# A change to a kernel

A Trainium2 kernel in Tile. Each change is traced through the code before it is run; then its result is given, and at the end why.

## The inputs

From the reference program:

~~~python
D_MODEL = 1024
BATCH = 1
SEQ = 256
DEPTH = 2
GRID_W = 64
CTX_LEN = 256
N_HEADS = 8
N_KV_HEADS = 2
HEAD_DIM = 128
Q_PER_KV = N_HEADS // N_KV_HEADS
ROPE_THETA = 10000.0
Q_BLOCK = 128
GLA_HEADS = 4
GLA_DK = D_MODEL // 2 // GLA_HEADS
GLA_DV = D_MODEL // GLA_HEADS
GLA_RANK = 16
GLA_TAU = 16.0
GLA_CHUNK = 64
CONV_CH = D_MODEL
CONV_WIDTH = 31
D_FF = -(-8 * D_MODEL // (3 * 256)) * 256
ALPHA = (2.0 * DEPTH) ** 0.25
BETA = (8.0 * DEPTH) ** -0.25
NORM_EPS = 1e-6
ATT_Q = N_HEADS * HEAD_DIM
ATT_KV = N_KV_HEADS * HEAD_DIM
GLA_K = GLA_HEADS * GLA_DK
GLA_V = GLA_HEADS * GLA_DV
N_BRANCH = 3
MEM_SPLITS = (ATT_KV, ATT_KV, GLA_K, GLA_V, 2 * GLA_RANK)
REST_SPLITS = (ATT_Q, GLA_K, GLA_V, 2 * CONV_CH, N_BRANCH * D_MODEL)
MEM_COLS = sum(MEM_SPLITS)
IN_COLS = MEM_COLS + sum(REST_SPLITS)
kernel_name = 'hybrid_gla_conformer_gqa_diffusion_trunk'
_drawn_inputs = setup_inputs
def setup_inputs(seed: int = 0) -> dict:
    key = jax.random.key(seed)
    ks = jax.random.split(key, 27)
    def nrm(i, shape, scale):
        return jax.random.normal(ks[i], shape, jnp.float32) * scale
    D = D_MODEL
    L = DEPTH
    return {
        'x': nrm(0, (BATCH, SEQ, D), 1.0),
        'c': nrm(1, (BATCH, D), 1.0),
        'ctx': nrm(2, (BATCH, CTX_LEN, D), 1.0),
        'c_ctx': nrm(3, (D,), 1.0),
        'w_ada': nrm(4, (L, D, 6 * D), 0.3 * D ** -0.5),
        'b_ada': nrm(5, (L, 6 * D), 0.02),
        'w_in': nrm(6, (L, D, IN_COLS), D ** -0.5),
        'q_norm': 1.0 + nrm(7, (L, HEAD_DIM), 0.02),
        'k_norm': 1.0 + nrm(8, (L, HEAD_DIM), 0.02),
        'w_att_o': nrm(9, (L, ATT_Q, D), ATT_Q ** -0.5),
        'gla_w_a2': nrm(10, (L, 2, GLA_RANK, GLA_K), GLA_RANK ** -0.5),
        'gla_b_a': nrm(11, (L, 2, GLA_K), 0.5),
        'gla_norm': 1.0 + nrm(12, (L, GLA_DV), 0.02),
        'w_gla_o': nrm(13, (L, GLA_V, D), GLA_V ** -0.5),
        'conv_w_dw': nrm(14, (L, CONV_WIDTH, 1, CONV_CH), CONV_WIDTH ** -0.5),
        'conv_b_dw': nrm(15, (L, CONV_CH), 0.02),
        'conv_ln_g': 1.0 + nrm(16, (L, CONV_CH), 0.02),
        'conv_ln_b': nrm(17, (L, CONV_CH), 0.02),
        'w_conv_o': nrm(18, (L, CONV_CH, D), CONV_CH ** -0.5),
        'w_out': nrm(19, (L, D, D), BETA * D ** -0.5),
        'ln1_g': 1.0 + nrm(20, (L, D), 0.02),
        'ln1_b': nrm(21, (L, D), 0.02),
        'w_ff_gate': nrm(22, (L, D, D_FF), D ** -0.5),
        'w_ff_up': nrm(23, (L, D, D_FF), D ** -0.5),
        'w_ff_down': nrm(24, (L, D_FF, D), BETA * D_FF ** -0.5),
        'ln2_g': 1.0 + nrm(25, (L, D), 0.02),
        'ln2_b': nrm(26, (L, D), 0.02),
    }
def setup_inputs(seed=0):
    import zlib
    import numpy as np
    out = dict(_drawn_inputs(seed))
    spreads = {}
    factors = {'ctx': 8.0,
     'c_ctx': 8.0,
     'b_ada': 6.691,
     'q_norm': 8.0,
     'k_norm': 8.0,
     'w_att_o': 7.242,
     'gla_w_a2': 8.0,
     'gla_b_a': 8.0,
     'gla_norm': 28.108,
     'conv_b_dw': 8.0,
     'conv_ln_g': 29.324,
     'conv_ln_b': 28.357}
    for name, (base, spread) in spreads.items():
        noise = np.random.default_rng([zlib.crc32(name.encode()), seed]).standard_normal(out[name].shape)
        drawn = base * np.exp(spread * noise) if base else spread * noise
        out[name] = jnp.asarray(drawn.astype(out[name].dtype))
    for name, factor in factors.items():
        out[name] = (out[name] * factor).astype(out[name].dtype)
    return out
~~~

## The kernel

This version passes the check below. Parts that the changes do not touch are left out, as marked.

~~~python
import math
import numpy as np
import concourse.bacc as bacc
import concourse.bass as bass
import concourse.tile as tile
from concourse import mybir
from concourse.bass_utils import run_bass_kernel_spmd
from concourse.masks import make_identity
F32 = mybir.dt.float32
F32R = mybir.dt.float32r
U8 = mybir.dt.uint8
BF16 = mybir.dt.bfloat16
AF = mybir.ActivationFunctionType
ALU = mybir.AluOpType
AX = mybir.AxisListType
DEPTH = 2
D = 1024
KC = 8
NH = 8
HD = 128
GH = 4
CW = 31
DFF = 2816
FC = DFF // 128
ALPHA = (2.0 * DEPTH) ** 0.25
EPS = 1e-6
QSCALE = 128 ** -0.5
CONV_LAG = (2500, 2500)
EVAC = 800
LATE = 40
NX_GLU, NX_FF = 2, 3
LEVELS = (1, 2, 4, 8, 16, 32, 64)
OFF = {1: 0, 2: 256, 4: 384, 8: 448, 16: 480, 32: 496, 64: 504, 128: 508}
NSUM = 510
FM_KG, FM_QG, FM_R, FM_GA, FM_GG, FM_GATE = 0, 4, 8, 16, 24, 32
C_TAP, C_CB, C_CG, C_CBETA, C_BA, C_GN, C_QN, C_KN, C_M1, C_M2, NCOL = 0, 248, 256, 264, 272, 280, 282, 283, 284, 285, 286
def cap(t, off, dims):
    a = t[:]
    return bass.AP(tensor=a.tensor, offset=a.offset + off, ap=[list(a.ap[0])] + [list(d) for d in dims])
def win(y, sel, off):
    return cap(y, sel.start * 271 + off, [[271, sel.stop - sel.start], [1, 256]])
class Trunk:
    BUFS = dict(hl=32, y=8, qt=8, kv=2, g=6, raw=5, whi=3, wlo=2, t4=4, tA=2, tB=4, pt=2, S=3, h1=3, sm=10, sa=8, sg=6, st=4,
                mc=4, cacc=1, jk=1)
    def __init__(self, nc, tc, I, O, pool, psum, cpool):
        self.nc, self.tc, self.I, self.O = nc, tc, I, O
        self.pool, self.psum, self.cpool = pool, psum, cpool
        self.n = 0
        self.fenced = self.lastmm = None
        self.bg = []
        self.ahead = 30
    def nm(self, s):
        self.n += 1
        return f"{s}_{self.n}"
    def T(self, tag, shape, dt=F32, name=None):
        return self.pool.tile(shape, dt, tag=tag, bufs=self.BUFS[tag], name=self.nm(name or tag))
    def pair(self, tag="hl"):
        return self.T(tag, [128, 512], F32R, name="hi"), self.T(tag, [128, 512], F32R, name="lo")
    def PS(self, tag, shape=(128, 512)):
        return self.psum.tile(list(shape), F32, tag=tag, bufs=dict(mm=4, tr=2, sd=2)[tag], name=self.nm(tag))
    def step(self, n=1):
        for _ in range(n):
            for g in self.bg[:2]:
                try:
                    next(g)
                except StopIteration:
                    self.bg.remove(g)
    def rstd(self, out, in_, mul, add, n, tag="sm"):
        nc = self.nc
        t = self.T(tag, [128, 4])
        if mul is None:
            nc.gpsimd.tensor_scalar(out=t[:, :n], in0=in_, scalar1=add, scalar2=None, op0=ALU.add)
        else:
            nc.gpsimd.tensor_scalar(out=t[:, :n], in0=in_, scalar1=mul, scalar2=add, op0=ALU.mult, op1=ALU.add)
        nc.gpsimd.tensor_tensor(out=out, in0=t[:, :n], in1=self.mhalf.to_broadcast([128, n]), op=ALU.pow)
    def split(self, hi, lo, src, eng=None):
        nc = self.nc
        nc.scalar.activation(out=hi, in_=src, func=AF.Copy)
        (eng or nc.vector).tensor_tensor(out=lo, in0=src, in1=hi.bitcast(F32), op=ALU.subtract)
    def wload(self, src, n=1024):
        nc, tc = self.nc, self.tc
        with tc.high_priority(offset=self.ahead):
            raw = self.T("raw", [128, 1024])
            nc.sync.dma_start(out=raw[:, :n], in_=src)
            hi = self.T("whi", [128, 1024], F32R)
            lo = self.T("wlo", [128, 1024], F32R)
            self.split(hi[:, :n], lo[:, :n], raw[:, :n])
        return hi, lo
    def wload_hl(self, src):
        nc = self.nc
        with self.tc.high_priority(offset=self.ahead):
            raw = self.T("raw", [128, 1024])
            nc.sync.dma_start(out=raw, in_=src)
            his, los = [], []
            for kk in range(2):
                hi, lo = self.pair()
                self.split(hi, lo, raw[:, kk * 512:(kk + 1) * 512])
                his.append(hi)
                los.append(lo)
        return his, los
    def evac(self):
        return self.tc.high_priority(offset=EVAC)
    def after(self, i, name):
        self.tc.add_manual_dep(i.ins, name, mybir.DependencyInfo(
            mybir.DependencyClass.NoSync, mybir.DependencyReason.DATA), reason="order")
    def mm(self, *a, **k):
        i = self.nc.tensor.matmul(*a, **k)
        if self.fenced is not None:
            self.after(i, self.fenced)
            self.fenced = None
        self.lastmm = i.ins.name
    def fence(self):
        self.fenced = self.lastmm
    def mm3(self, ps, w, xs, first, last):
        (wh, wl), (xh, xl) = w, xs
        mm = self.mm
        mm(ps, wh, xh, start=first, stop=False)
        mm(ps, wh, xl, start=False, stop=False)
        mm(ps, wl, xh, start=False, stop=last)
    def fm(self, src, ps, mov, m=128):
        hi, lo = self.wload(src, KC * m)
        for k in range(KC):
            s = slice(k * m, (k + 1) * m)
            self.mm3(ps, (hi[:, s], lo[:, s]), mov[k], k == 0, k == KC - 1)
    def tm(self, srcs, stat, tiles, tail, done, pre=None, ncol=512, deep=False):
        pss = [self.PS("mm") for _ in tiles]
        nk = 2 * len(srcs)
        mm = self.mm
        def part(i, t, j, hi, lo):
            o = pss[i][:, :ncol]
            for kk in range(2):
                k = 2 * j + kk
                s = slice(kk * ncol, (kk + 1) * ncol)
                wh, wl = (hi[kk], lo[kk]) if deep and j >= len(srcs) - tail else (hi[:, s], lo[:, s])
                xh, xl = stat(t, k)
                mm(o, xh, wh, start=(k == 0), stop=False)
                mm(o, xh, wl, start=False, stop=False)
                mm(o, xl, wh, start=False, stop=(k == nk - 1))
        for j in range(len(srcs) - tail):
            if pre:
                pre(j)
# ... lines 142 to 145 left out
        ws = []
        for j in range(len(srcs) - tail, len(srcs)):
            if pre:
                pre(j)
            ws.append(self.wload_hl(srcs[j]) if deep else self.wload(srcs[j], 2 * ncol))
        for i, t in enumerate(tiles):
            for j, (hi, lo) in enumerate(ws):
                part(i, t, len(srcs) - tail + j, hi, lo)
            done(i, t, pss[i])
            if i < tail:
                self.step()
    def consts(self):
        nc, I, cp = self.nc, self.I, self.cpool
        def C(name, shape, dt=F32):
            return cp.tile(shape, dt, name=name)
        self.xin = []
        self.ident = C("ident", [128, 128])
        make_identity(nc, self.ident)
        self.mhalf = C("mhalf", [128, 1])
        nc.vector.memset(self.mhalf, -0.5)
        self.onecol = C("onecol", [128, 1])
        nc.vector.memset(self.onecol, 1.0 / D)
        self.onesD = C("onesD", [128, 128])
        nc.vector.memset(self.onesD, 1.0 / D)
        self.sel = C("sel", [128, 2])
        for g in range(2):
            nc.vector.tensor_reduce(out=self.sel[:, g:g + 1], in_=self.ident[:, 16 * g:128:32], op=ALU.add, axis=AX.X)
        self.sc = C("sc", [128, KC, 32])
        self.masks = C("masks", [128, len(LEVELS), 128], U8)
    def load_consts(self):
        nc, I = self.nc, self.I
        mf = self.T("t4", [128, len(LEVELS), 128], name="mf")
        nc.sync.dma_start(out=mf, in_=I["masks"])
        nc.vector.tensor_copy(self.masks, mf)
    def layer_consts(self, l):
        nc, I = self.nc, self.I
        cols = self.cpool.tile([128, NCOL], F32, tag="cols", bufs=1, name=self.nm("cols"))
        nc.sync.dma_start(out=cols, in_=I["cols"][l])
        for a, n in ((C_TAP, 8 * CW), (C_CG, 16), (C_GN, 2)):
            nc.vector.tensor_scalar(out=cols[:, a:a + n], in0=cols[:, a:a + n], scalar1=0.5, scalar2=None,
                                    op0=ALU.mult)
        self.col = cols
        qk = self.T("h1", [128, 2, 128], name="qk")
        nc.sync.dma_start(out=qk, in_=I["qknorm"][l].unsqueeze(0).to_broadcast([128, 2, 128]))
        cs = self.T("t4", [128, 2, 2, 128], name="cs")
        nc.sync.dma_start(out=cs, in_=I["cossin"])
        rope = self.T("t4", [128, 2, 2, 2, 128], name="rope")
        self.rope = [rope[:, i] for i in range(2)]
        for w in range(2):
            for t in range(2):
                nc.gpsimd.tensor_tensor(out=self.rope[w][:, t], in0=cs[:, t],
                                        in1=qk[:, w:w + 1, :].to_broadcast([128, 2, 128]), op=ALU.mult)
    def silu_c(self):
        nc = self.nc
        c = self.T("tB", [128, KC, 32])
        nc.sync.dma_start(out=c, in_=self.I["cc"])
        t = self.T("tB", [128, KC, 32])
        nc.scalar.activation(out=t, in_=c, func=AF.Tanh, scale=0.5)
        nc.vector.tensor_scalar(out=t, in0=t, scalar1=0.5, scalar2=0.5, op0=ALU.mult, op1=ALU.add)
        nc.vector.tensor_tensor(out=self.sc, in0=t, in1=c, op=ALU.mult)
    def ada_head(self, l, res):
        nc, I = self.nc, self.I
        b = self.T("mc", [128, 2, 2, KC], name="b0")
        nc.sync.dma_start(out=b, in_=I["b0"][l])
        nc.vector.tensor_scalar(out=b[:, :, 1, :], in0=b[:, :, 1, :], scalar1=1.0, scalar2=None, op0=ALU.add)
        mc = self.T("mc", [128, 32], name="modcol")
        res[(l, 0)] = mc
        for j in range(4):
            ps = self.PS("sd")
            for i in range(4):
                if l == 0 and j % 2:
                    raw = [self.T("qt", [128, 512], name="ada") for _ in range(2)]
                    for kk in range(2):
                        nc.sync.dma_start(out=raw[kk], in_=I["w_ada0"][l, j, i][:, kk * 512:(kk + 1) * 512])
                else:
                    raw = self.T("raw" if l else "t4", [128, 1024], name="ada")
                    nc.sync.dma_start(out=raw, in_=I["w_ada0"][l, j, i])
                    raw = [raw[:, :512], raw[:, 512:]]
                for kk in range(2):
                    k = 2 * i + kk
                    g = k % 4
                    nc.tensor.matmul(ps[32 * g:32 * g + 32, :], self.sc[:, k, :], raw[kk],
                                     start=(k < 4), stop=(k >= 4))
                yield
            m = self.T("cacc", [128, 512], name="m")
            nc.vector.tensor_copy(m, ps)
            tr = self.PS("tr", (128, 8))
            for t in range(4):
                nc.tensor.matmul(tr[:, 2 * t:2 * t + 2], m[:, t * 128:(t + 1) * 128], self.sel, start=True, stop=True)
            nc.vector.tensor_tensor(out=mc.rearrange("p (s h k) -> p s h k", s=2, h=2)[:, :, :, 2 * j:2 * j + 2],
                                    in0=tr.rearrange("p (h t s) -> p s h t", h=2, t=2),
                                    in1=b[:, :, :, 2 * j:2 * j + 2], op=ALU.add)
            yield
    def ada_gen(self, l, r, res):
        nc, I = self.nc, self.I
        ps = self.PS("mm")
        for k in range(KC):
            for hf in range(2):
# ... lines 244 to 258 left out
        mc = self.T("mc", [128, 32], name="modcol")
# ... lines 260 to 273 left out
    def stats(self, st):
        nc = self.nc
        mv = self.T("sm", [128, 2])
        nc.vector.bn_aggr(out=mv, in_=st)
        rs = self.T("sm", [128, 1])
        self.rstd(rs, mv[:, 1:2], None, EPS, 1)
        return mv, rs
# ... lines 281 to 320 left out
    def roped(self, x, c, tab, n, eng):
        eng.tensor_tensor(out=c, in0=x, in1=tab[:, 0:1, :].to_broadcast([128, n, 128]), op=ALU.mult)
        eng.tensor_tensor(out=x, in0=x, in1=tab[:, 1:2, :].to_broadcast([128, n, 128]), op=ALU.mult)
        sw = x.rearrange("p n (i two) -> p n i two", two=2)
        cw = c.rearrange("p n (i two) -> p n i two", two=2)
        eng.tensor_tensor(out=cw, in0=cw, in1=sw[:, :, :, ::-1], op=ALU.add)
    def q_proc(self, t, n, ps, rope):
        nc = self.nc
        ss = self.T("sm", [128, 4])
        sc = self.cpool.tile([128, 4], F32, tag="qsc", bufs=16, name=self.nm("qsc"))
# ... lines 331 to 348 left out
    def attend(self, st, n, oa, ntok):
# ... lines 350 to 353 left out
        P = {}
# ... lines 355 to 371 left out
        def values(hh, tt):
            h = 4 * n + hh
            t = 2 * st + tt
            p = P.pop((hh, tt))
            tr = self.PS("tr", (128, 4, 128))
            for c in range(nkc):
                nc.tensor.transpose(tr[:, c, :], p[:, c * 128:(c + 1) * 128], self.ident)
            pt = self.T("pt", [128, 4, 128], name="pt")
            nc.scalar.activation(out=pt[:, :nkc], in_=tr[:, :nkc, :], func=AF.Copy)
            po = self.PS("sd", (128, 128))
            for c in range(nkc):
                nc.tensor.matmul(po, self.v[:, ko // 128 + c, n * 128:(n + 1) * 128],
                                 pt[:, c, :], start=(c == 0), stop=(c == nkc - 1))
            cpg = 512 // ntok
            hi, lo = oa[h // cpg]
            a = (h % cpg) * 256 + t * 128
# ... lines 388 to 396 left out
    def gla_prep(self, h):
        nc = self.nc
        ea = [self.T("tB", [128, 512], name="ea") for _ in range(2)]
        sums = [self.T("t4", [128, 2, NSUM], name="sums") for _ in range(2)]
        w = self.T("h1", [128, 2, 128], name="w2raw")
        nc.sync.dma_start(out=w[:, 0, :], in_=self.I["w2"][self.l, h])
        nc.scalar.activation(out=w[:, 1, :].bitcast(F32R), in_=w[:, 0, :], func=AF.Copy)
        w2 = self.T("S", [128, 256], F32R, name="w2")
        nc.vector.scalar_tensor_tensor(out=w2[:, :128], in0=w[:, 1, :], scalar=self.col[:, C_M1:C_M1 + 1],
                                       in1=w[:, 0, :], op0=ALU.mult, op1=ALU.add)
        for d in range(2):
            ps = self.PS("sd")
            nc.tensor.matmul(ps, w2[64 * d:64 * d + 64, :128], self.glrT[64 * d:64 * d + 64, :], start=True, stop=True)
            b = self.col[:, C_BA + d * 4 + h:C_BA + d * 4 + h + 1]
            nc.scalar.activation(out=ea[d], in_=ps, func=AF.Abs, bias=b)
# ... lines 412 to 414 left out
        for d in range(2):
            nc.scalar.activation(out=ea[d], in_=ea[d], func=AF.Exp, scale=-1.0)
        for d in range(2):
            nc.scalar.activation(out=ea[d], in_=ea[d], func=AF.Ln, bias=1.0)
        for s in (1, 0):
            for d in range(2):
                g = sums[s][:, d, 0:256]
                nc.vector.tensor_tensor(out=g, in0=g, in1=ea[d][:, s * 256:(s + 1) * 256], op=ALU.subtract)
            for lev in LEVELS:
                a, n = OFF[lev], 256 // lev
                nc.vector.tensor_tensor(out=sums[s][:, :, a + n:a + n + n // 2], in0=sums[s][:, :, a:a + n:2],
                                        in1=sums[s][:, :, a + 1:a + n:2], op=ALU.add)
            nc.scalar.activation(out=sums[s], in_=sums[s], func=AF.Exp, scale=1.0 / 16)
        return sums
    def gla_head(self, h, kq, vg, og, last, me):
        nc = self.nc
        W = 256
        E = self.gla_prep(h)
        yield
        while self.bg[0] is not me[0]:
            yield
        X, at = {}, {}
        order = (1, 0)
        for s in order:
            X[s] = self.T("kv", [128, 4, W], name="X")
            nc.scalar.activation(out=cap(X[s], W, [[2 * W, 2], [1, W]]),
                                 in_=kq[s][:, 0:1, :].to_broadcast([128, 2, W]), func=AF.Copy)
            if last and s == 1:
                continue
            nc.vector.tensor_tensor(out=cap(X[s], 2 * W, [[-2 * W, 2], [1, W]]), in0=E[s][:, :, 0:W],
                                    in1=kq[s][:, 1:2, :].to_broadcast([128, 2, W]), op=ALU.mult)
            at[s] = self.T("h1", [128, 2, 128], name="at")
            ps = self.PS("sd", (128, 2, 128))
            for c in range(2):
                a = slice(c * 128, (c + 1) * 128)
                nc.tensor.matmul(ps[:, c, :], kq[s][:, 0, a], kq[s][:, 1, a], start=True, stop=True)
            nc.vector.scalar_tensor_tensor(out=at[s], in0=ps, scalar=2.0,
                                           in1=self.ident.unsqueeze(1).to_broadcast([128, 2, 128]),
                                           op0=ALU.mult, op1=ALU.mult)
        yield
        for i, lev in enumerate(LEVELS):
            nb = W // (2 * lev)
            for s in order:
                full = not (last and s == 1)
                if full:
                    ps = self.PS("sd", (128, 2, 128))
                    dims = [[2 * W + lev, 2], [1, lev]]
                    if 64 // lev > 1:
                        dims = [[2 * lev, 64 // lev]] + dims
                    if lev == 1:
                        kk = kq[s][:, 0, :]
                    else:
                        kk = self.T("h1", [128, W], name="kk")
                        dk = [[2 * lev, nb], [2 * W + lev, 2], [1, lev]]
                        nc.scalar.activation(out=cap(kk, 0, [[2 * lev, nb], [lev, 2], [1, lev]]), in_=cap(X[s], W, dk),
                                             func=AF.Copy)
                    for c in range(2):
                        nc.tensor.matmul(ps[:, c, :], kk[:, c * 128:(c + 1) * 128], cap(X[s], c * 128, dims),
                                         start=True, stop=True)
                    nc.vector.copy_predicated(at[s], self.masks[:, i:i + 1, :].to_broadcast([128, 2, 128]), ps)
                o = OFF[lev]
                if full:
                    a = cap(X[s], 2 * W + lev, [[W, 2], [2 * lev, nb], [1, lev]])
                    t = cap(E[s], o, [[NSUM, 2], [2, nb], [0, lev]])
                else:
                    a = cap(X[s], 3 * W + lev, [[2 * lev, nb], [1, lev]])
                    t = cap(E[s], NSUM + o, [[2, nb], [0, lev]])
                nc.vector.tensor_tensor(out=a, in0=a, in1=t, op=ALU.mult)
                if full:
                    a = cap(X[s], 0, [[W, 2], [2 * lev, nb], [1, lev]])
                    t = cap(E[s], NSUM + o + 1, [[-NSUM, 2], [2, nb], [0, lev]])
                else:
                    a = cap(X[s], W, [[2 * lev, nb], [1, lev]])
                    t = cap(E[s], o + 1, [[2, nb], [0, lev]])
                nc.vector.tensor_tensor(out=a, in0=a, in1=t, op=ALU.mult)
            if i % 2:
                yield
        S = {}
        for s in order:
            need = [(0, 0), (1, 1)] if s == 0 else [(0, 0), (0, 1), (1, 1), (1, 0)]
            tr = self.PS("tr", (128, 4, 128))
            for i, (d, c) in enumerate(need):
                nc.tensor.transpose(tr[:, i, :], X[s][:, 1 + 2 * d, c * 128:(c + 1) * 128], self.ident)
            kt = self.T("tB", [128, 4, 128], name="kt")
            nc.scalar.activation(out=kt[:, :len(need)], in_=tr[:, :len(need)], func=AF.Copy)
            before = {}
            if s == 0:
                before[(0, 0)], before[(1, 1)] = S[0], S[1]
            for r in range(len(need) // 2):
                up = self.PS("sd", (128, 2, 256))
                for d in range(2):
                    i = r if d == 0 else len(need) // 2 + r
                    c = need[i][1]
                    nc.tensor.matmul(up[:, d, :], kt[:, i, :], vg[s][:, c, :], start=True, stop=True)
                    new = self.T("S", [128, 256], name="S")
                    old = before.get((d, c))
                    if old is None:
                        nc.scalar.activation(out=new, in_=up[:, d, :], func=AF.Copy)
                    else:
                        e = E[s][:, d, NSUM - 2 + c:NSUM - 1 + c]
# ... lines 515 to 522 left out
            if last and s == 1:
                continue
            tr = self.PS("tr", (128, 2, 2, 128))
            for c in range(2):
                a = slice(c * 128, (c + 1) * 128)
                ps = self.PS("sd")
                ops = [(at[s][:, c, :], vg[s][:, c, :])]
                for d in range(2):
                    if before.get((d, c)) is not None:
                        ops.append((X[s][:, 2 - 2 * d, a], before[(d, c)]))
                for i, (l, r) in enumerate(ops):
                    nc.tensor.matmul(ps[:, :256], l, r, start=(i == 0), stop=(i == len(ops) - 1))
                on = self.T("h1", [128, 256], name="on")
                ss = self.T("sg", [128, 1])
                nc.scalar.activation(out=on, in_=ps[:, :256], func=AF.Square, accum_out=ss)
                rs = self.T("sg", [128, 1])
                self.rstd(rs, ss, 1.0 / 256, EPS, 1, "sg")
                nc.scalar.activation(out=on, in_=ps[:, :256], func=AF.Copy, scale=rs)
                for e in range(2):
                    nc.tensor.transpose(tr[:, e, c, :], on[:, e * 128:(e + 1) * 128], self.ident)
            for e in range(2):
                o = og[2 * h + e] if not last else og[h]
                a = slice(s * W, (s + 1) * W) if not last else slice(e * W, (e + 1) * W)
                nc.scalar.activation(out=o[:, a], in_=tr[:, e].rearrange("p c t -> p (c t)"), func=AF.Copy,
                                     scale=self.col[:, C_GN + e:C_GN + e + 1])
            yield
    def conv_gen(self, ys, grp, ntok, hl):
        nc = self.nc
        cpg = 512 // ntok
        y = ys[grp]
        for ci in range(cpg):
            k = grp * cpg + ci
            tap = lambda t: self.col[:, C_TAP + k * CW + t:C_TAP + k * CW + t + 1]
            cb = self.col[:, C_CB + k:C_CB + k + 1]
            sel = slice(0, 2) if cpg == 1 else slice(ci, ci + 1)
            n = 2 if cpg == 1 else 1
            acc = self.T("cacc", [128, n, 256], name="acc")
            nc.vector.tensor_scalar(out=acc, in0=win(y, sel, 0), scalar1=tap(0), scalar2=cb,
                                    op0=ALU.mult, op1=ALU.add)
            order = [t for t in range(1, CW) if t != 15] + [15]
            for i, t in enumerate(order):
                out = win(y, sel, 15) if t == 15 else acc
                nc.vector.scalar_tensor_tensor(out=out, in0=win(y, sel, t), scalar=tap(t), in1=acc,
                                               op0=ALU.mult, op1=ALU.add)
                if i % 8 == 7:
                    yield
            yv = win(y, sel, 15)
            if k == 0:
                nc.gpsimd.tensor_copy(self.csum_v(ntok), yv)
            else:
                nc.gpsimd.tensor_tensor(out=self.csum_v(ntok), in0=self.csum_v(ntok), in1=yv, op=ALU.add)
            yield
    def csum_v(self, ntok):
        return self.csum.rearrange("p (s t) -> p s t", t=256)[:, :ntok // 256, :]
    def conv_fin(self, ys, ntok, hl):
        nc = self.nc
        cpg = 512 // ntok
        ng = KC // cpg
        pm = self.PS("sd")
        nc.tensor.matmul(pm[:, :ntok], self.onesD, self.csum[:, :ntok], start=True, stop=True)
        nt = ntok // 128
        pv = self.PS("sd")
        acc = self.csum
        for g in range(ng):
            yv = win(ys[g], slice(0, 2), 15)
            mean = pm.rearrange("p (s t) -> p s t", t=256) if cpg == 1 else \
                pm[:, :256].unsqueeze(1).to_broadcast([128, 2, 256])
            nc.vector.tensor_tensor(out=yv, in0=yv, in1=mean, op=ALU.subtract)
            sq = self.T("tB", [128, 2, 256], name="sq")
            nc.scalar.activation(out=sq, in_=yv, func=AF.Square)
            av = acc.rearrange("p (s t) -> p s t", t=256)
            if g == 0:
                nc.gpsimd.tensor_copy(av, sq)
            else:
                nc.gpsimd.tensor_tensor(out=av, in0=av, in1=sq, op=ALU.add)
            yield
        if cpg == 2:
            nc.gpsimd.tensor_tensor(out=acc[:, :256], in0=acc[:, :256], in1=acc[:, 256:], op=ALU.add)
        for t in range(nt):
            nc.tensor.matmul(pv[:, t:t + 1], acc[:, t * 128:(t + 1) * 128], self.onecol, start=True, stop=True)
        var = self.T("sg", [128, 4])
        nc.vector.tensor_copy(var[:, :nt], pv[:, :nt])
        rs = self.T("sg", [128, 4])
        self.rstd(rs[:, :nt], var[:, :nt], None, EPS, nt, "sg")
        dg = self.T("tB", [128, 4, 128], name="dg")
        for t in range(nt):
            nc.vector.tensor_scalar(out=dg[:, t, :], in0=self.ident, scalar1=rs[:, t:t + 1], scalar2=float(D),
                                    op0=ALU.mult, op1=ALU.mult)
        pr = self.PS("sd")
        for t in range(nt):
            nc.tensor.matmul(pr[:, t * 128:(t + 1) * 128], self.onesD, dg[:, t, :], start=True, stop=True)
        yield
        for g in range(ng):
            yv = win(ys[g], slice(0, 2), 15)
            r = pr.rearrange("p (s t) -> p s t", t=256) if cpg == 1 else \
                pr[:, :256].unsqueeze(1).to_broadcast([128, 2, 256])
            nc.vector.tensor_tensor(out=yv, in0=yv, in1=r, op=ALU.mult)
            th = self.T("pt", [128, 2, 256], name="th")
            for out, func in ((th, AF.Tanh), (yv, AF.Identity)):
                for ci in range(cpg):
                    k = g * cpg + ci
                    sel = slice(0, 2) if cpg == 1 else slice(ci, ci + 1)
                    nc.scalar.activation(out=out[:, sel], in_=yv[:, sel], func=func,
                                         scale=self.col[:, C_CG + k:C_CG + k + 1],
                                         bias=self.col[:, C_CBETA + k:C_CBETA + k + 1])
            nc.vector.scalar_tensor_tensor(out=yv, in0=th, scalar=1.0, in1=yv, op0=ALU.add, op1=ALU.mult)
            hi = self.T("hl", [128, 512], F32R, name="cvh")
            lo = self.T("hl", [128, 512], F32R, name="cvl")
            self.split(hi.rearrange("p (s t) -> p s t", t=256), lo.rearrange("p (s t) -> p s t", t=256), yv)
            hl.append((hi, lo))
            yield
    def post_load(self, t, xsrc, tags):
        u = [self.T(g, [128, 512], name="u") for g in tags]
        for n in range(2):
            self.nc.sync.dma_start(out=u[n], in_=xsrc[t][:, n * 512:(n + 1) * 512])
        return u, self.T("st", [128, 2, 6])
    def post_a(self, us, n, ps, fs, gate):
        nc = self.nc
        u, st = us
        nc.vector.scalar_tensor_tensor(out=ps, in0=ps, scalar=fs, in1=gate[:, n * 512:(n + 1) * 512],
                                       op0=ALU.mult, op1=ALU.mult)
        nc.vector.scalar_tensor_tensor(out=u[n], in0=u[n], scalar=ALPHA, in1=ps, op0=ALU.mult, op1=ALU.add)
        nc.vector.bn_stats(out=st[:, n, :], in_=u[n])
    def post_b(self, t, us, ln, xdst, nxt, tag):
# ... lines 647 to 650 left out
        for n in range(2):
            a = slice(n * 512, (n + 1) * 512)
            nc.vector.scalar_tensor_tensor(out=u[n], in0=u[n], scalar=mv[:, 0:1], in1=ln[0][:, a],
                                           op0=ALU.subtract, op1=ALU.mult)
# ... lines 655 to 658 left out
        if nxt is None:
            return
        mv, rs = self.stats(st)
        xn = [self.T(tag, [128, 512], name="xn") for _ in range(2)]
# ... lines 663 to 667 left out
    def out_phase(self, srcs, stat, tiles, fs, l, lni, xsrc, xdst, nxt, hook):
        nc, I = self.nc, self.I
        ln = []
        for i in range(2):
            b = self.T("t4", [128, 1024], name="lnb")
            nc.sync.dma_start(out=b, in_=I["lnrows"][l, 2 * lni + i].unsqueeze(0).to_broadcast([128, 1024]))
            ln.append(b)
        for st in range(len(tiles) // 2):
# ... lines 676 to 681 left out
                def done(i, t, ps):
                    self.post_a(us[t], n, ps, fs, gate)
                    if n == 1:
                        self.post_b(t, us[t], ln, xdst, nxt, "g" if st == 0 and lni == 0 else "tB")
# ... lines 686 to 690 left out
        nc, tc, I, O = self.nc, self.tc, self.I, self.O
# ... lines 692 to 718 left out
    def mixer_in(self, l, xn, mod):
        h = [self.pair() for _ in range(KC)]
        mc = mod.pop((l, 0))
        def prep(s, ks=range(0, KC, 2)):
            self.modulate([xn[2 * s], xn[2 * s + 1]], s, mc[:, s * 16:s * 16 + 8],
                          mc[:, s * 16 + 8:s * 16 + 16], lambda k: h[k], lambda k: s * 256, ks)
        return h, prep
    def layer(self, l, xn, mod, x0, x1, x2, mgd):
        nc, tc, I = self.nc, self.tc, self.I
        last = l == DEPTH - 1
        tiles = [0, 1] if last else [0, 1, 2, 3]
        ntok = 128 * len(tiles)
# ... lines 731 to 736 left out
        def step(n=1):
            if ada:
                try:
                    next(ada[0])
                except StopIteration:
                    ada.pop(0)
            self.step(n)
        def movs(units):
            return [(units[k // cpg][0][:, (k % cpg) * ntok:(k % cpg + 1) * ntok],
                     units[k // cpg][1][:, (k % cpg) * ntok:(k % cpg + 1) * ntok])
                    for k in range(len(units) * cpg)]
        def group(src, g, mov, sl=None):
            ps = self.PS("mm")
            for ci in range(cpg):
                if sl is None:
                    self.fm(src(g * cpg + ci), ps[:, ci * ntok:(ci + 1) * ntok], mov)
                else:
                    self.fm(src(g * cpg + ci), ps[:, sl], [(a[:, sl], b[:, sl]) for a, b in mov])
                step()
            return ps
        def staged(first, total, prep, body):
            for st in range(2):
                if st:
                    prep(st)
                for g in range(first):
                    sl = slice(st * 256, st * 256 + 256)
                    body(g, sl, sl)
            for g in range(first, total):
                body(g, slice(0, 512), None)
# ... lines 766 to 772 left out
        self.csum = self.cpool.tile([128, 512], F32, tag="csum", bufs=1, name=self.nm("csum"))
# ... lines 774 to 792 left out
        def kv(pre=None):
            self.kT = self.T("kv", [128, 2, 512], name="kT")
            self.v = self.T("kv", [128, 4, 256], name="v")
            self.tm([I["wkv"][l, j] for j in range(4)], stat, [0, 1, 2, 3], tail=1 if pre else 2,
                    done=lambda i, t, ps: self.k_proc(t, ps, t < 2), pre=pre)
        def start(j):
            for s in range(2):
                prep1(s, (2 * j,))
            for _ in range(5):
                next(self.ada0, None)
        def qkv():
            if last:
                prep1(1)
                kv()
            for n in range(2):
                self.tm([I["wq"][l, n, j] for j in range(4)], stat, tiles, tail=2,
                        done=lambda i, t, ps: self.q_proc(t, n, ps, t < 2))
                for st in range(ntok // 256):
                    a = self.attend(st, n, oa, ntok)
                    self.bg.append(a)
                    attn.append(a)
# ... lines 814 to 825 left out
        self.glrT = self.cpool.tile([128, 512], F32R, tag="glrT", bufs=1, name=self.nm("glrT"))
# ... lines 827 to 897 left out
        def finish(gens):
            while any(g in self.bg for g in gens):
                self.step()
# ... lines 901 to 906 left out
        def mid():
            finish(heads[:1])
            gla_in(2)
        branch(0, oa, 0, None, mid)
        sg, ogs = [], []
        def gates():
            for g in range(ng):
                pg = group(wfm(FM_GATE + 8), g, hx)
                th = self.T("y", [128, 557], name="sg")
                tv = cap(th, 0, [[1, 512]])
                with self.evac():
                    nc.scalar.activation(out=tv, in_=pg, func=AF.Tanh, scale=0.5)
                sg.append(tv)
        def outs():
            for g in range(ng):
                pr = group(wfm(FM_R), g, hx)
                t = self.T("hl" if last else "tA", [128, 512], name="rs")
                with self.evac():
                    nc.scalar.activation(out=t, in_=pr, func=AF.Tanh, scale=0.5)
                    nc.vector.scalar_tensor_tensor(out=t, in0=t, scalar=1.0, in1=pr, op0=ALU.add, op1=ALU.mult)
                ogs.append(t)
                if not last:
                    gated(g)
        def gated(g):
            t = ogs[g]
            nc.vector.tensor_tensor(out=t, in0=t, in1=og[g], op=ALU.mult)
            ogs[g] = pair()
            self.split(*ogs[g], t)
# ... lines 935 to 955 left out
        def tok(units):
            def f(t, k):
                o = (k % cpg) * ntok + t * 128
                return units[k // cpg][0][:, o:o + 128], units[k // cpg][1][:, o:o + 128]
            return f
        mc, mc2 = mod.pop((l, 1)), mod.pop((l, 2))
        xm = {}
        h2 = []
        def prep2(s):
            if not h2:
                h2.extend(pair() for _ in range(ng))
            self.modulate([xm.pop(2 * s), xm.pop(2 * s + 1)], s, mc[:, s * 16 + 8:s * 16 + 16],
                          mc2[:, s * 16:s * 16 + 8], lambda k: h2[k // cpg],
                          lambda k: (k % cpg) * ntok + s * 256)
        self.out_phase([[I["wout"][l, n, j] for j in range(4)] for n in range(2)], tok(mg), tiles, 0.5, l, 0,
                       x0, x1, xm, lambda: prep2(0))
# ... lines 972 to 977 left out
        def ffn(g, sl, only):
# ... lines 979 to 984 left out
            nc.vector.tensor_tensor(out=th[:, sl], in0=th[:, sl], in1=pu[:, sl], op=ALU.mult)
            if len(act) <= g:
                if g < 8:
                    act.append(pair("hl"))
                elif g < 12:
                    act.append(tuple(cap(self.T("y", [128, 557], F32R), 0, [[1, 512]]) for _ in range(2)))
                elif g < 16:
                    act.append(pair("qt"))
                elif g < 18:
                    x = self.T("kv", [128, 2, 512], F32R)
                    act.append((x[:, 0, :], x[:, 1, :]))
                elif g < 21:
                    act.append(pair("g"))
                else:
                    x = self.T("t4", [128, 2, 512], F32R)
                    act.append((x[:, 0, :], x[:, 1, :]))
            hi, lo = act[g]
            self.split(hi[:, sl], lo[:, sl], th[:, sl])
        if last:
            for g in range(FC // cpg):
                ffn(g, slice(0, 512), None)
        else:
            staged(NX_FF, FC // cpg, prep2, ffn)
        while ada:
            step()
        def next_in():
            self.nexth = self.mixer_in(l + 1, xn, mod)
            self.nexth[1](0)
        self.out_phase([[I["wdown"][l, n, j] for j in range(FC // 2)] for n in range(2)], tok(act), tiles, 0.5,
                       l, 1, x1, x2, None if last else xn, next_in)
def rope_tables():
    t = np.arange(256)
    row = (t // 64).astype(np.float32)
    col = (t % 64).astype(np.float32)
    inv = (np.float32(10000.0) ** (-np.arange(0, 64, 2, dtype=np.float32) / np.float32(64))).astype(np.float32)
    ang = np.concatenate([row[:, None] * inv, col[:, None] * inv], axis=-1).astype(np.float32)
    c, s = np.cos(ang).astype(np.float32), np.sin(ang).astype(np.float32)
    ce = np.repeat(c, 2, axis=1)
    se = np.stack([s, -s], axis=-1).reshape(256, 128)
    cs = np.stack([ce, se], axis=1).reshape(2, 128, 2, 128)
    return np.ascontiguousarray(cs.transpose(1, 0, 2, 3))
def level_masks():
    j = np.arange(128)[:, None]
    i = np.arange(128)[None, :]
    m = [((j // (2 * s) == i // (2 * s)) & (j // s != i // s)) for s in LEVELS]
    return np.ascontiguousarray(np.stack(m, axis=1).astype(np.float32))
def pack(x, c, ctx, c_ctx, w_ada, b_ada, w_in, q_norm, k_norm, w_att_o, gla_w_a2, gla_b_a, gla_norm, w_gla_o,
         conv_w_dw, conv_b_dw, conv_ln_g, conv_ln_b, w_conv_o, w_out, ln1_g, ln1_b, w_ff_gate, w_ff_up, w_ff_down,
         ln2_g, ln2_b):
    L = DEPTH
    f = lambda a: np.ascontiguousarray(a)
    def fmaj(w, m=128):
        l, k, n = w.shape
        return f(w.reshape(l, k // 128, 128, n // m, m).transpose(0, 3, 2, 1, 4).reshape(l, n // m, 128, k // 128 * m))
    def tmaj(w, n=512):
        l, k, nn = w.shape
        kk = 1024 // n
        return f(w.reshape(l, k // (128 * kk), kk, 128, nn // n, n).transpose(0, 4, 1, 3, 2, 5)
                 .reshape(l, nn // n, k // (128 * kk), 128, 1024))
    col = lambda a, n: a.reshape(L, n, 128).transpose(0, 2, 1)
    taps = conv_w_dw.reshape(L, CW, 8, 128).transpose(0, 3, 2, 1).reshape(L, 128, 8 * CW)
    row = np.arange(128) % 64
    lows = np.broadcast_to(-np.stack([row // 16 == 1, row // 32 == 1], axis=1).astype(np.float32), (L, 128, 2))
    cols = np.concatenate([
        taps, col(conv_b_dw, 8), col(conv_ln_g, 8), col(conv_ln_b, 8),
        gla_b_a.reshape(L, 2, 4, 128).transpose(0, 3, 1, 2).reshape(L, 128, 8),
        col(gla_norm, 2), q_norm.reshape(L, 128, 1), k_norm.reshape(L, 128, 1), lows], axis=2)
    w2 = np.zeros((L, 4, 2, 4, 16, 128), np.float32)
    w2[:, :, :, :3] = gla_w_a2.reshape(L, 2, 16, 4, 128).transpose(0, 3, 1, 2, 4)[:, :, :, None]
    w2 = w2.reshape(L, 4, 128, 128)
    glr = np.concatenate([2048 + 16 * d + np.arange(16) for d in (0, 0, 0, 0, 1, 1, 1, 1)])
    cc = np.concatenate([np.broadcast_to(a.reshape(8, 128).T[:, :, None], (128, 8, 16)) for a in (c, c_ctx)], axis=2)
    w0 = f(w_ada[:, :, :2048].reshape(L, 4, 2, 128, 2, 4, 256).transpose(0, 5, 1, 3, 2, 4, 6).reshape(L, 4, 4, 128, 1024))
    b0 = f(np.broadcast_to(b_ada[:, :2048].reshape(L, 1, 2, 8, 128).transpose(0, 4, 1, 2, 3), (L, 128, 2, 2, 8)))
    b = np.broadcast_to(b_ada.reshape(L, 3, 4, 1, 512), (L, 3, 4, 32, 512)).reshape(L, 3, 128, 512)
    fm_cols = np.concatenate([np.arange(512, 1024), np.arange(3104, 3616), np.arange(3616, 4640),
                              np.arange(4640, 5664), np.arange(5664, 6688), np.arange(6688, 9760)])
    return {
        "x": f(np.concatenate([x[0], ctx[0]], axis=0).reshape(4, 128, D)),
        "cc": f(cc), "w_ada": f(w_ada[:, :, 2048:]), "w_ada0": w0, "b0": b0, "b_ada": f(b[:, 1:]),
        "masks": level_masks(), "cossin": rope_tables(), "cols": f(cols), "w2": w2,
        "qknorm": f(np.stack([q_norm, k_norm], axis=1)),
        "lnrows": f(np.stack([ln1_g, ln1_b, ln2_g, ln2_b], axis=1)),
        "wfm": fmaj(w_in[:, :, fm_cols]),
        "wkv": tmaj(w_in[:, :, 0:512])[:, 0], "wvg": tmaj(w_in[:, :, 1024:2048], 256),
        "wglr": fmaj(w_in[:, :, glr])[:, 0], "wq": tmaj(w_in[:, :, 2080:3104]),
        "wbr": f(np.stack([fmaj(w_att_o), fmaj(w_gla_o), fmaj(w_conv_o)], axis=1)),
        "wout": tmaj(w_out), "wff": f(np.stack([fmaj(w_ff_gate), fmaj(w_ff_up)], axis=1)), "wdown": tmaj(w_ff_down),
    }
def kernel(**inputs):
    arrays = pack(**{k: np.asarray(v) for k, v in inputs.items()})
    nc = bacc.Bacc("TRN2", target_bir_lowering=False, num_devices=1)
    I = {k: nc.dram_tensor("in_" + k, a.shape, mybir.dt.from_np(a.dtype), kind="ExternalInput").ap()
         for k, a in arrays.items()}
    O = {"out": nc.dram_tensor("out_x", (2, 128, D), F32, kind="ExternalOutput").ap()}
    with tile.TileContext(nc) as tc:
        with tc.tile_pool(name="cp", bufs=1) as cpool, tc.tile_pool(name="sb", bufs=1) as pool, \
                tc.tile_pool(name="ps", bufs=1, space=bass.MemoryType.PSUM) as psum:
            Trunk(nc, tc, I, O, pool, psum, cpool).run()
    r = run_bass_kernel_spmd(nc, [{"in_" + k: a for k, a in arrays.items()}], core_ids=[0])
    return r.results[0]["out_x"].reshape(1, 256, D)
~~~

## The check

Each version is built for the chip and then run in the instruction-level simulator with its race detector on. The run must end, and the outputs must be finite and agree with the reference within bounds. A version can fail by a data race, a semaphore race, a deadlock, NaN or inf, wrong values, a read of memory that it has not written, or a refusal by the build. The simulator fills memory that was never written with NaN and refuses most reads of bytes that still belong to an earlier tile. Tile gives a tile its slot at its first write; tiles of one tag take their slots in the order in which the code first writes them, while other ready work may be reordered; a deadlock over slots is found when the kernel is built. The race detector takes semaphore waits and drains, with what follows from them, as order. Queue order serves between TensorE's matmuls and transposes, except in the row-tile case below; on another engine it does not order a compute instruction's write after an earlier compute instruction's read, whatever the distance. It also counts as data races, when nothing orders them, two engines on one PSUM bank and 32-partition quadrant, reads included; two matmuls from different row tiles of one tiling mode into one bank and quadrant; and two Pool instructions in which different Q7 cores both read or both write the same 16 partitions, the cores being counted from each operand's start partition. A wait on an engine's compute instruction covers its earlier compute instructions. Most reads of SBUF or PSUM bytes last written under another tensor's name are refused, padding included.

## Change 1, to the kernel above

~~~diff
--- before.py
+++ after.py
@@ -41,7 +41,7 @@
     return cap(y, sel.start * 271 + off, [[271, sel.stop - sel.start], [1, 256]])
 class Trunk:
     BUFS = dict(hl=32, y=8, qt=8, kv=2, g=6, raw=5, whi=3, wlo=2, t4=4, tA=2, tB=4, pt=2, S=3, h1=3, sm=10, sa=8, sg=6, st=4,
-                mc=4, cacc=1, jk=1)
+                mc=4, cacc=1, jk=1, near=1)
     def __init__(self, nc, tc, I, O, pool, psum, cpool):
         self.nc, self.tc, self.I, self.O = nc, tc, I, O
         self.pool, self.psum, self.cpool = pool, psum, cpool
@@ -171,12 +171,14 @@
         for g in range(2):
             nc.vector.tensor_reduce(out=self.sel[:, g:g + 1], in_=self.ident[:, 16 * g:128:32], op=ALU.add, axis=AX.X)
         self.sc = C("sc", [128, KC, 32])
-        self.masks = C("masks", [128, len(LEVELS), 128], U8)
+        self.masks = C("masks", [128, 416], U8)
+        self.two = C("two", [128, 32])
     def load_consts(self):
         nc, I = self.nc, self.I
-        mf = self.T("t4", [128, len(LEVELS), 128], name="mf")
+        mf = self.T("t4", [128, 448], name="mf")
         nc.sync.dma_start(out=mf, in_=I["masks"])
-        nc.vector.tensor_copy(self.masks, mf)
+        nc.vector.tensor_copy(self.masks, mf[:, :416])
+        nc.vector.tensor_copy(self.two, mf[:, 416:])
     def layer_consts(self, l):
         nc, I = self.nc, self.I
         cols = self.cpool.tile([128, NCOL], F32, tag="cols", bufs=1, name=self.nm("cols"))
@@ -433,7 +435,7 @@
         yield
         while self.bg[0] is not me[0]:
             yield
-        X, at = {}, {}
+        X, at, near = {}, {}, {}
         order = (1, 0)
         for s in order:
             X[s] = self.T("kv", [128, 4, W], name="X")
@@ -444,23 +446,25 @@
             nc.vector.tensor_tensor(out=cap(X[s], 2 * W, [[-2 * W, 2], [1, W]]), in0=E[s][:, :, 0:W],
                                     in1=kq[s][:, 1:2, :].to_broadcast([128, 2, W]), op=ALU.mult)
             at[s] = self.T("h1", [128, 2, 128], name="at")
-            ps = self.PS("sd", (128, 2, 128))
+            near[s] = self.T("near", [128, 2, 32])
+            ps = self.PS("sd", (128, 2, 32))
             for c in range(2):
-                a = slice(c * 128, (c + 1) * 128)
-                nc.tensor.matmul(ps[:, c, :], kq[s][:, 0, a], kq[s][:, 1, a], start=True, stop=True)
-            nc.vector.scalar_tensor_tensor(out=at[s], in0=ps, scalar=2.0,
-                                           in1=self.ident.unsqueeze(1).to_broadcast([128, 2, 128]),
-                                           op0=ALU.mult, op1=ALU.mult)
+                for b in range(4):
+                    a = slice(c * 128 + b * 32, c * 128 + b * 32 + 32)
+                    nc.tensor.matmul(ps[b * 32:b * 32 + 32, c, :], kq[s][:, 0, a], kq[s][:, 1, a], start=True, stop=True)
+            nc.vector.tensor_tensor(out=near[s], in0=ps, in1=self.two.unsqueeze(1).to_broadcast([128, 2, 32]),
+                                    op=ALU.mult)
         yield
         for i, lev in enumerate(LEVELS):
             nb = W // (2 * lev)
             for s in order:
                 full = not (last and s == 1)
                 if full:
-                    ps = self.PS("sd", (128, 2, 128))
+                    n = 32 if lev < 32 else 128
+                    ps = self.PS("sd", (128, 2, n))
                     dims = [[2 * W + lev, 2], [1, lev]]
-                    if 64 // lev > 1:
-                        dims = [[2 * lev, 64 // lev]] + dims
+                    if n // 2 // lev > 1:
+                        dims = [[2 * lev, n // 2 // lev]] + dims
                     if lev == 1:
                         kk = kq[s][:, 0, :]
                     else:
@@ -469,9 +473,21 @@
                         nc.scalar.activation(out=cap(kk, 0, [[2 * lev, nb], [lev, 2], [1, lev]]), in_=cap(X[s], W, dk),
                                              func=AF.Copy)
                     for c in range(2):
-                        nc.tensor.matmul(ps[:, c, :], kk[:, c * 128:(c + 1) * 128], cap(X[s], c * 128, dims),
-                                         start=True, stop=True)
-                    nc.vector.copy_predicated(at[s], self.masks[:, i:i + 1, :].to_broadcast([128, 2, 128]), ps)
+                        for a in range(0, 128, n):
+                            nc.tensor.matmul(ps[a:a + n, c, :], kk[:, c * 128 + a:c * 128 + a + n],
+                                             cap(X[s], c * 128 + a, dims), start=True, stop=True)
+                    if lev == 32:
+                        nc.scalar.activation(out=at[s], in_=ps, func=AF.Copy)
+                    elif lev == 64:
+                        m = self.masks[:, 160:288].unsqueeze(1).to_broadcast([128, 2, 128])
+                        nc.vector.copy_predicated(at[s], m, ps)
+                        m = self.masks[:, 288:416].rearrange("p (b i) -> p b i", b=4)
+                        for c in range(2):
+                            nc.vector.copy_predicated(at[s][:, c, :].rearrange("p (b i) -> p b i", b=4), m,
+                                                      near[s][:, c:c + 1, :].to_broadcast([128, 4, 32]))
+                    else:
+                        m = self.masks[:, i * 32:i * 32 + 32].unsqueeze(1).to_broadcast([128, 2, 32])
+                        nc.vector.copy_predicated(near[s], m, ps)
                 o = OFF[lev]
                 if full:
                     a = cap(X[s], 2 * W + lev, [[W, 2], [2 * lev, nb], [1, lev]])
@@ -1027,7 +1043,9 @@
     j = np.arange(128)[:, None]
     i = np.arange(128)[None, :]
     m = [((j // (2 * s) == i // (2 * s)) & (j // s != i // s)) for s in LEVELS]
-    return np.ascontiguousarray(np.stack(m, axis=1).astype(np.float32))
+    near = [a[:, :32] | a[:, 32:64] | a[:, 64:96] | a[:, 96:] for a in m[:5] + [j == i]]
+    return np.ascontiguousarray(np.concatenate(near[:5] + [m[6], j // 32 == i // 32, near[5] * 2], axis=1)
+                                .astype(np.float32))
 def pack(x, c, ctx, c_ctx, w_ada, b_ada, w_in, q_norm, k_norm, w_att_o, gla_w_a2, gla_b_a, gla_norm, w_gla_o,
          conv_w_dw, conv_b_dw, conv_ln_g, conv_ln_b, w_conv_o, w_out, ln1_g, ln1_b, w_ff_gate, w_ff_up, w_ff_down,
          ln2_g, ln2_b):
~~~

### Trace

1. The hunks, in order.
 - `BUFS` gains `near=1`, a new SBUF tag with one slot.
 - `consts`: `masks` goes from [128, 7, 128] U8 to [128, 416] U8. A new constant `two` is [128, 32] F32.
 - `load_consts`: `mf` (tag `t4`) is [128, 448]; two `tensor_copy` calls fill `masks` and `two`.
 - `gla_head` setup: a dict `near`; per `s` a tile of tag `near` [128, 2, 32]; the `sd` PSUM tile shrinks to (128, 2, 32); eight 32-column matmuls; the product with `two` is written to `near[s]`. `at[s]` loses its early write.
 - `gla_head` level loop: n is 32 below level 32 and 128 otherwise; `dims` follow n; levels 1 to 16 predicate into `near[s]`, 32 copies into `at[s]`, 64 merges.
 - `level_masks` returns 448 columns.

2. Mask layout. `near[:5]` gives 5 × 32 = 160 columns, `m[6]` brings that to 288, `j // 32 == i // 32` to 416, and `near[5] * 2` to 448. The reads `160:288`, `288:416` and `i * 32:i * 32 + 32` for i = 0..4 (last 128:160) agree. `two` takes `mf[:, 416:]`, 32 columns, value 2 where j % 32 == i. Folding by OR keeps the mask within each 32-block, because a level below 32 never crosses one. `I["masks"]` takes its shape from the array, so the DMA matches [128, 448]. Both constants are written before any head reads them, under their own names.

3. Matmul operands. At n = 32, `ps[a:a + n, c, :]` starts at partitions 0, 32, 64, 96. The Trainium skill's TensorE page lets an output start partition of that kind select the column tile; K stays 128, so all four share one row tile and queue order serves. Stationary `kk[:, c*128+a : +32]` has 32 columns. Moving dims: lev 1 gives [[2,16],[513,2],[1,1]], 32 columns; lev 4 gives [[8,4],[516,2],[1,4]], 32; lev 16 has 32 // 2 // 16 = 1, so [[528,2],[1,16]], 32. Lev 32 uses n = 128: [[64,2],[544,2],[1,32]], 128. Lev 64: [[576,2],[1,64]], 128. All fit the PSUM slice.

4. Are all bytes of `at[s]` defined? Level 32's `activation` fills [128, 2, 128] from a `ps` that both matmuls covered. Level 64 then overrides the cross-64 entries, and the 32-block mask puts `near` on the diagonal blocks. What remains is pairs in one 64-block but different 32-blocks, which is exactly level 32. The arithmetic stands.

5. Tag `h1`, three slots. First writes now run: `kk` for levels 2, 4, 8, 16 (two each), then kk(32, s=1), `at[1]`, kk(32, s=0), `at[0]`, kk(64, s=1), kk(64, s=0). With `at[1]` and `at[0]` held, one slot serves the level-64 `kk` tiles in turn; each is released by its own matmuls. No cycle arises from this tag alone.

6. Tag `near`, one slot. In layer 0 `last` is False, so the setup loop does not `continue` for s = 1, and both iterations reach `near[s] = self.T("near", [128, 2, 32])`. First writes in code order are `near[1]`, then `near[0]`. Question: can `near[1]` be released before `near[0]` is needed? Its last reader is the level-64 `copy_predicated(..., near[s][:, c:c + 1, :]...)`, and it is also written at levels 1 to 16. So `near[0]` gets no slot until every s = 1 step through level 64 is done. Since ready work may be reordered, that alone is not yet a cycle: s = 1 could run ahead, if its other tiles allow it.

7. The other tile is `ps`, tag `sd`, `sd=2` in `PS`. First writes in code order:
 - P1: setup, s = 1. Read by the product into `near[1]`; released.
 - P2: setup, s = 0. Its only reader is `tensor_tensor(out=near[s], in0=ps, ...)` for s = 0, which has no slot for its output. P2 stays held.
 - P3: lev 1, s = 1. Takes P1's slot; read by `copy_predicated(near[s], m, ps)` on `near[1]`; released.
 - P4: lev 1, s = 0. Takes P3's slot. Its reader predicates into `near[0]`, so it comes after that tile's first write. P4 stays held.
 - P5: lev 2, s = 1. Needs a third slot; P2 and P4 hold both.
 Tiles of one tag are first written in code order, so P5 cannot pass in front of P4, nor P3 in front of P2.

8. Following the circle: P5 waits for P2 or P4; both wait for readers that need `near[0]`; `near[0]` waits for the release of `near[1]`; that release waits for the lev 2 predication of `near[1]`, which reads P5. Other users of `sd` (`gla_prep` of another head, `conv_gen`) cannot help: they only add demand, and none writes `near[0]`. The generator's `yield`s change where foreign instructions stand in the code, not the order P1..P5 among themselves.

9. Does a line loosen it? `T` passes `bufs=self.BUFS[tag]`, here 1, and the name does not alter the tag. The omitted lines of `gla_head` come after the level loop and cannot release `near[1]` earlier, because its level-64 read is printed. In the last layer only s = 0 makes a `near` tile, but layer 0's heads are scheduled first.

10. Remaining places. Space: `masks` drops from 896 to 416 bytes, `two` adds 128 and `near` 256, so the total does not grow. `copy_predicated` takes U8 masks with F32 data as before; the 3-D views are [128, 2, 32] and [128, 4, 32] on all three operands. The DVE reads PSUM through one input only in the product with `two`. No build refusal is visible ahead of slot assignment.

11. Weighing. Values, masks and operand shapes hold. The one fault is the single `near` slot shared by two live tiles, closed into a cycle by the two `sd` banks, and it holds on every schedule that respects first-write order. The forecast is a deadlock over slots, found when the kernel is built, in the first GLA head of layer 0.

Verdict before the run: it deadlocks (chance of passing: 3 in 100).

### Result

The version deadlocked.

~~~text
DeadlockException: Deadlock detected!
Tile cols_2188_10664 (needed by I-10665, InstDMACopy from kernel.py::185) is waiting for a slot of tag 'cols' of pool 'cp' (bufs=1); all of that tag's slots are held by cols_36_176.
Tile X_840_3672 (needed by I-3673, InstActivation from kernel.py::442) is waiting for a slot of tag 'kv' of pool 'sb' (bufs=2); all of that tag's slots are held by X_711_2971, X_715_2986.
Tile near_717_2990 (needed by I-3000, InstTensorTensor from kernel.py::455) is waiting for a slot of tag 'near' of pool 'sb' (bufs=1); all of that tag's slots are held by near_713_2975.
Tile sd_729_3089 (needed by I-3092, InstMatmult from kernel.py::477) is waiting for a slot of tag 'sd' of pool 'ps' (bufs=2); all of that tag's slots are held by sd_718_2991, sd_728_3077.
Tile tg_833_3631 (needed by I-3632, InstActivation from kernel.py::895) is waiting for a slot of tag 'tA' of pool 'sb' (bufs=2); all of that tag's slots are held by tg_766_3352, tg_803_3505.
Tile mm_834_3633 (needed by I-3640, InstMatmult from kernel.py::107) is waiting for a slot of tag 'mm' of pool 'ps' (bufs=4); all of that tag's slots are held by mm_747_3256, mm_767_3354, mm_804_3507, mm_816_3561.
Tile wlo_868_3809 (needed by I-3811, InstTensorTensor from kernel.py::79) is waiting for a slot of tag 'wlo' of pool 'sb' (bufs=2); all of that tag's slots are held by wlo_837_3637, wlo_852_3709.
Tile whi_887_3914 (needed by I-3916, InstActivation from kernel.py::78) is waiting for a slot of tag 'whi' of pool 'sb' (bufs=3); all of that tag's slots are held by whi_836_3636, whi_851_3708, whi_867_3808.
Tile raw_948_4252 (needed by I-4253, InstDMACopy from kernel.py::84) is waiting for a slot of tag 'raw' of pool 'sb' (bufs=5); all of that tag's slots are held by raw_866_3806, raw_886_3912, raw_903_4009, raw_919_4086, raw_922_4092.
If the tiles on a line above must be live at the same time, raise bufs= for their tag or give some of them another tag.
[cut]
~~~

## Trying a fix

Steps 6 to 8 found this fault: `near_717_2990` is s = 0 and the holder `near_713_2975` is s = 1, while `sd_718_2991` and `sd_728_3077` keep `sd_729_3089` out. A repair must supply one `near` slot per stream, since both live through level 64.

~~~diff
--- before.py
+++ after.py
@@ -42,5 +42,5 @@
 class Trunk:
     BUFS = dict(hl=32, y=8, qt=8, kv=2, g=6, raw=5, whi=3, wlo=2, t4=4, tA=2, tB=4, pt=2, S=3, h1=3, sm=10, sa=8, sg=6, st=4,
-                mc=4, cacc=1, jk=1, near=1)
+                mc=4, cacc=1, jk=1, near=2)
     def __init__(self, nc, tc, I, O, pool, psum, cpool):
         self.nc, self.tc, self.I, self.O = nc, tc, I, O
~~~

With two slots `near[0]` is written while `near[1]` lives, so every setup and level `ps` finds its reader and frees its `sd` slot. The next head reuses each slot after its level-64 reads. Space is the new risk: 512 bytes of `near` and 128 of `two` against 480 saved in `masks`, 160 bytes more per partition than the passing kernel in a nearly full SBUF. Tag `h1` still has a free third slot, so no second deadlock is expected. Chance of passing: 90 in 100.

The patched version was refused by the build.

~~~text
ValueError: Not enough space for pool "sb" with 199.75 kb per partition, max_allocated=0 in MemoryType.SB. There was 199.59375 kb per partition left
  Pool allocated at kernel.py:1099
  line 1099, in kernel: with tc.tile_pool(name="cp", bufs=1) as cpool, tc.tile_pool(name="sb", bufs=1) as pool, \
~~~

### A second try, on top of the first

The run no longer prints a deadlock; the first patch fell short because its second slot does not fit. Pool `sb` needs 199.75 kb per partition and 199.59375 kb is left, short by 0.15625 kb, or 160 bytes. The count agrees: `near=2` costs 512 bytes and `two` 128, while `masks` saves 480, net 160 over the kernel that passed, which therefore had nothing spare. The slot must stay, so 160 bytes must come from elsewhere. Columns 160:288 and 288:416 of `masks` are 256 bytes that only select rectangles: rows and columns on opposite sides of 64, and the four diagonal 32-blocks. Copies of those partition and column slices move the same elements without a mask. Dropping either mask alone frees only 128 bytes, so both go.

~~~diff
--- before.py
+++ after.py
@@ -172,12 +172,12 @@
             nc.vector.tensor_reduce(out=self.sel[:, g:g + 1], in_=self.ident[:, 16 * g:128:32], op=ALU.add, axis=AX.X)
         self.sc = C("sc", [128, KC, 32])
-        self.masks = C("masks", [128, 416], U8)
+        self.masks = C("masks", [128, 160], U8)
         self.two = C("two", [128, 32])
     def load_consts(self):
         nc, I = self.nc, self.I
-        mf = self.T("t4", [128, 448], name="mf")
+        mf = self.T("t4", [128, 192], name="mf")
         nc.sync.dma_start(out=mf, in_=I["masks"])
-        nc.vector.tensor_copy(self.masks, mf[:, :416])
-        nc.vector.tensor_copy(self.two, mf[:, 416:])
+        nc.vector.tensor_copy(self.masks, mf[:, :160])
+        nc.vector.tensor_copy(self.two, mf[:, 160:])
     def layer_consts(self, l):
         nc, I = self.nc, self.I
@@ -480,10 +480,8 @@
                         nc.scalar.activation(out=at[s], in_=ps, func=AF.Copy)
                     elif lev == 64:
-                        m = self.masks[:, 160:288].unsqueeze(1).to_broadcast([128, 2, 128])
-                        nc.vector.copy_predicated(at[s], m, ps)
-                        m = self.masks[:, 288:416].rearrange("p (b i) -> p b i", b=4)
-                        for c in range(2):
-                            nc.vector.copy_predicated(at[s][:, c, :].rearrange("p (b i) -> p b i", b=4), m,
-                                                      near[s][:, c:c + 1, :].to_broadcast([128, 4, 32]))
+                        for a in (0, 64):
+                            nc.vector.tensor_copy(at[s][a:a + 64, :, 64 - a:128 - a], ps[a:a + 64, :, 64 - a:128 - a])
+                        for a in range(0, 128, 32):
+                            nc.vector.tensor_copy(at[s][a:a + 32, :, a:a + 32], near[s][a:a + 32])
                     else:
                         m = self.masks[:, i * 32:i * 32 + 32].unsqueeze(1).to_broadcast([128, 2, 32])
@@ -1045,6 +1043,5 @@
     m = [((j // (2 * s) == i // (2 * s)) & (j // s != i // s)) for s in LEVELS]
     near = [a[:, :32] | a[:, 32:64] | a[:, 64:96] | a[:, 96:] for a in m[:5] + [j == i]]
-    return np.ascontiguousarray(np.concatenate(near[:5] + [m[6], j // 32 == i // 32, near[5] * 2], axis=1)
-                                .astype(np.float32))
+    return np.ascontiguousarray(np.concatenate(near[:5] + [near[5] * 2], axis=1).astype(np.float32))
 def pack(x, c, ctx, c_ctx, w_ada, b_ada, w_in, q_norm, k_norm, w_att_o, gla_w_a2, gla_b_a, gla_norm, w_gla_o,
          conv_w_dw, conv_b_dw, conv_ln_g, conv_ln_b, w_conv_o, w_out, ln1_g, ln1_b, w_ff_gate, w_ff_up, w_ff_down,
~~~

The constants shrink by 256 bytes against a shortage of 160, which leaves 96 spare per partition. The input is now 5 × 32 + 32 = 192 columns, matching `mf`, `masks` and `two`. Level 64 writes the same elements of `at[s]` as before, from slices that start at partitions 0, 32, 64 and 96. The remaining risk is a fault in the column-tiled matmuls or their order that neither build reached; each quadrant has its own start, so that weighs little. Chance of passing: 90 in 100.

The patched version passed the check.

The pass confirms that two `near` slots end the deadlock and that the layout fits; it was not run on a chip. It also bears out the column-tiled matmuls and the folded masks below level 32. The fault is cured with no extra order. Given up are the two level-64 masks and their three `copy_predicated` calls per stream, now six slice copies.

## Why change 1 failed

Tiles of one tag are first written in code order, a rule stated with the check, so the `sd` tile of level 1 for s = 0 takes a slot before the one of level 2 for s = 1, although its reader has no slot for its output; with the setup tile of s = 0 it then holds both slots of `sd`. Before the change each product and predication wrote `at[s]`, of tag `h1` with three slots, so both streams had a target.

The second fault is space. A tag takes its `bufs` times its largest tile, and the constants and pool `sb` share one SBUF partition. The change with one slot stayed 96 bytes below the kernel above, since -480 + 128 + 256 is -96. Its second slot adds 256, which gives the 160 bytes missing in the first try's result. One slot therefore fits but deadlocks, and two do not fit beside the 416-byte `masks`.

On a chip. The build stops while the instructions are being ordered, so no program exists and nothing reaches a chip.

On a chip. The build stops while the instructions are being ordered, so no program exists and nothing reaches a chip.

The trace in hindsight. Steps 6 to 8 decided it, and the cycle that they trace holds. The result settles the doubt in step 6 whether s = 1 could run ahead. Step 8 names `conv_gen` as a user of `sd`, but its printed code takes no PSUM tile; it is `conv_fin` that calls `self.PS("sd")`. Step 10 leaves out the [128, 2, 128] view of the first level-64 `copy_predicated`. Neither detail touches the verdict. The total of step 10 is right for one slot, but it did not ask whether the slot that step 6 found missing would fit. The values of step 4 were not run in the failing version; the patched version ran the same arithmetic, with slice copies at level 64.

To carry over. When a change adds a tile per stream inside a loop over several streams, count how many are live at once against the tag's `bufs`, then check whether a stream left without a slot holds slots of another tag, in SBUF or PSUM, that the stream with the slot needs to finish. Before raising `bufs`, add the new slot to the space total.
